# Transformer block combining delta-rule recurrence, causal attention and feed-forward layer

A Trainium2 kernel in Tile, and a series of changes to it. Each change is traced through the code, then its result is given.

The kernel normalises and transposes `x` into a high and low float32r pair `hT`, and forms most projections by three matmuls per product, spilling them to DRAM tiles. Generators such as `gate`, `norms`, `pre_pair`, `merge` and the `unit_` functions interleave the projections with a chunked delta-rule recurrence over 64-row chunks. Attention follows in 128-row query blocks: `at_s` forms negated scores plus `stripT`, takes the row minimum and exponentiates, `at_t` transposes, and `at_v` multiplies by the values. The output mix then fills the `HB` blocks and the sums `T1` to `T4` for a feed-forward product computed with seven block products in place of eight. Tiles share slots by tag, and the framework derives the semaphores from each tile's reads and writes.

## The kernel

This version passes the check below. Parts that the changes do not touch are left out, as marked.

~~~python
import math
import numpy as np
import concourse.bass as bass
import concourse.tile as tile
from concourse import mybir
F32 = mybir.dt.float32
F32R = mybir.dt.float32r
I32 = mybir.dt.int32
AF = mybir.ActivationFunctionType
OP = mybir.AluOpType
AX = mybir.AxisListType
PSUM = bass.MemoryType.PSUM
DRAM = bass.MemoryType.DRAM
P = 128
S = 1024
D = 1024
KB = D // P
NH = 8
DH = 64
CH = 64
DFF = 4 * D
NORM_EPS = 1e-6
GN_EPS = 64e-5
MAGIC = 0x5F3759DF
DECAY = 0.5 * math.exp(-0.5)
NEG = 1e30
WAIT = {'mrg1.0': 26.0, 'mrg1.3': 4.0, 'mrg2.0': 15.5, 'mrg3.0': 19.5, 'vo3_1': 10.5, 'pre1.0': 12.5, 'e0': 14.5, 'mrg0.0': 29.5, 'vo0_1': 18.5, 'pre3.0': 7.0, 'ab0': 13, 'ab1': 3.0, 'norm3': 3, 'norm2': 7.5, 'vo1_0': 6, 'pre0.0': 6.5, 'vo0_0': 13.0, 'mrg1.2': 5.0, 'vo2_1': 9.5, 'pre2.0': 9.0, 'vo1_1': 6.5, 'vo2_0': 8.0, 'vo3_0': 12.0, 'mrg3.1': 3.5, 'e2': 2, 'c2.2': 1, 'pre1.3': 4, 'T4': 1, 'mrg3.3': 1, 'e4': 1.0, 'VU3': 5.5, 'c3.1': 4.0, 'c6.2': 1.5, 'EO1_1': 1, 'PE4': 4.5, 'e1.0': 2.5, 'e5': 2.5, 'pre2': 0, 'EO0_1': 2, 'e6.0': 0, 'VU7': 1.5, 'ab0.0': 1.5, 'T5': 1, 'e7': 6, 'VU1': 6, 'ab5.0': 4, 'e6': 1.0, 'c4.0': 1, 'EO4_0': 11.0, 'e5.0': 0, 'ab2.0': 2.5, 'c1.1': 2.0, 'e3': 2.0, 'EO5_1': 11.5, 'VU4': 6.0, 'c1.2': 1, 'ab4': 0, 'e7.0': 0.5, 'EO5_0': 2.5, 'c5.2': 1, 'c2.1': 2.5, 'T1': 5, 'ab3': 0, 'pre1': 0, 'pre2.1': 0, 'mrg2.2': 4, 'c0': 2, 'EO2_1': 6, 'e1': 0, 'X0': 2.0, 'w0': 1.75, 't0': 0.75, 'T0.0': 0.5, 'X1': 2.25, 'w1': 0, 't1': 0.75, 'T1.0': 0.5, 'V0': 1.25, 'X2': 4.25, 'w2': 1.75, 't2': 0.75, 'T2.0': 0.5, 'X3': 4.25, 'w3': 1.75, 't3': 0.75, 'T3.0': 0, 'V1': 1.25, 'X4': 0, 'w4': 2.25, 't4': 2, 'T4.0': 0, 'S4.0': 1.5, 'X5': 2.5, 'w5': 1.75, 't5': 0.75, 'T5.0': 0, 'S5.0': 1.5, 'V2': 1.25, 'X6': 1.75, 'w6': 1.75, 't6': 2.75, 'T6.0': 2.75, 'S6.0': 1.5, 'X7': 3.25, 'w7': 0, 't7': 0.75, 'T7.0': 0, 'S7.0': 3.5, 'V3': 1.25, 'X8': 2.0, 'w8': 1.75, 't8': 1.25, 'T8.0': 0.5, 'X9': 5.0, 'w9': 1.75, 't9': 0, 'T9.0': 0.5, 'V4': 1.25, 'X10': 2.25, 'w10': 0, 't10': 0.75, 'T10.0': 0.5, 'X11': 4.25, 'w11': 2.25, 't11': 0.75, 'T11.0': 0.5, 'V5': 4.25, 'X12': 0, 'w12': 1.75, 't12': 2, 'T12.0': 1.0, 'S12.0': 1.5, 'X13': 2.5, 'w13': 0, 't13': 0.75, 'T13.0': 2.75, 'S13.0': 1.5, 'V6': 1.25, 'X14': 2.75, 'w14': 2.75, 't14': 0.75, 'T14.0': 0.75, 'S14.0': 3.5, 'X15': 2.75, 'w15': 1.75, 't15': 2.75, 'T15.0': 0, 'S15.0': 1.5, 'V7': 1.25, 'X16': 2.0, 'w16': 1.75, 't16': 0.75, 'T16.0': 0.5, 'X17': 3.0, 'w17': 1.75, 't17': 3.0, 'T17.0': 1.5, 'V8': 1.25, 'X18': 4.25, 'w18': 3.75, 't18': 0.75, 'T18.0': 0.5, 'X19': 0.25, 'w19': 1.75, 't19': 0.75, 'T19.0': 0.5, 'V9': 1.25, 'X20': 2.5, 'w20': 3.25, 't20': 0.75, 'T20.0': 0.5, 'S20.0': 1.5, 'X21': 2.5, 'w21': 1.75, 't21': 3.75, 'T21.0': 0.75, 'S21.0': 1.5, 'V10': 1.25, 'X22': 2.75, 'w22': 1.75, 't22': 0.75, 'T22.0': 0.75, 'S22.0': 1.5, 'X23': 2.75, 'w23': 4.75, 't23': 0.75, 'T23.0': 0.25, 'S23.0': 1.5, 'V11': 1.25, 'X24': 1.5, 'w24': 1.25, 't24': 0.75, 'T24.0': 0.5, 'X25': 2.25, 'w25': 1.75, 't25': 0.75, 'T25.0': 0.5, 'V12': 3.75, 'X26': 2.25, 'w26': 1.75, 't26': 2.75, 'T26.0': 0.5, 'X27': 2.25, 'w27': 1.75, 't27': 0.75, 'T27.0': 0.5, 'V13': 1.25, 'X28': 2.5, 'w28': 1.75, 't28': 1.25, 'T28.0': 1.0, 'S28.0': 1.5, 'X29': 2.5, 'w29': 0, 't29': 0.75, 'T29.0': 0.25, 'S29.0': 2.0, 'V14': 1.25, 'X30': 5.75, 'w30': 1.75, 't30': 3.75, 'T30.0': 0.75, 'S30.0': 1.5, 'X31': 3.25, 'w31': 1.75, 't31': 0.75, 'T31.0': 0.75, 'S31.0': 1.5, 'V15': 1.25, 'S26': 0.5, 'S23': 0, 'mrg2.1': 4, 'PE6': 4, 'VU6': 1.5, 'S10': 5, 'ab6.0': 3, 'c5.0': 1, 'T6': 4.5, 'EO2_0': 1.5, 'VT0.0': 0.5, 'S30': 4, 'c7.1': 2.0, 'e4.0': 3, 'EO3_1': 0, 'T3': 0, 'VT3.0': 1.5, 'c4.1': 1, 'S24': 3, 'EO7_0': 0, 'S12': 2.5, 'ab1.0': 4}
PRI = (300, 600, 3500, 2500)
PC_GPRE, PC_GFFN, PC_GATT, PC_MU, PC_MUL = 0, 8, 16, 20, 32
PC_W0, PC_A0, PC_KK, PC_KA, PC_RK, PC_N = 34, 38, 42, 46, 50, 54
CC_ID, CC_BONE, CC_MASK, CC_MK32, CC_MN, CC_N = 0, 128, 130, 258, 322, 386
def hybrid_kernel(tc, x, par, cst, strip, win, wup_lora, gup, gnwb, grow, wout, wup, wdown, out, dbg=None):
    nc = tc.nc
    PE, V, A, G = nc.tensor, nc.vector, nc.scalar, nc.gpsimd
    dbg = dbg or {}
    def mm(o, lhsT, rhs, start=True, stop=True):
        return PE.matmul(o, lhsT, rhs, start=start, stop=stop, skip_group_check=True)
    def mm_h(o, lhsT, rhs, start=True, stop=True):
        for s_ in range(2):
            last = mm(o[64 * s_:64 * s_ + 64], lhsT[:, 64 * s_:64 * s_ + 64], rhs, start, stop)
        return last
    def tr_h(o, src, idn):
        for s_ in range(2):
            PE.transpose(o[64 * s_:64 * s_ + 64], src[:, 64 * s_:64 * s_ + 64], idn)
    def mm3(o, lh, ll, rh, rl, start, stop):
        mm(o, lh, rh, start, False)
        mm(o, ll, rh, False, False)
        mm(o, lh, rl, False, stop)
    with (
        tc.tile_pool(name="const", bufs=1) as cp,
        tc.tile_pool(name="stage", bufs=2) as stg,
        tc.tile_pool(name="small", bufs=2) as sm,
        tc.tile_pool(name="psum", bufs=2, space=PSUM) as ps,
        tc.tile_pool(name="dram", bufs=1, space=DRAM) as dp,
        tc.tile_pool(name="top", bufs=1, side="right") as tp,
    ):
        top = tp.tile([P, 56], F32, name="top")
        nc.gpsimd.memset(top[0:1, 0:1], 0.0)
        eps = cp.tile([P, 32], F32, name="eps")[:, 0:1]
        c = cp.tile([P, CC_N], F32, name="cst")
        pr = cp.tile([P, PC_N], F32, name="par")
# ... lines 62 to 64 left out
        def rsqrt(y, xin, n, nm, tg=""):
            p = xin.shape[0]
            ti = sm.tile([P, 16], I32, name=f"rsi_{nm}", tag="rsi" + tg)[:p, :n]
            m = sm.tile([P, 16], F32, name=f"rsm_{nm}", tag="rsm" + tg)[:p, :n]
            V.tensor_scalar(ti, xin.bitcast(I32), 1, None, op0=OP.logical_shift_right)
            V.tensor_scalar(y.bitcast(I32), ti, -1, MAGIC, op0=OP.mult, op1=OP.add)
            for _ in range(3):
                V.tensor_tensor(m, y, y, OP.mult)
                V.scalar_tensor_tensor(m, m, -0.5, xin, OP.mult, OP.mult)
                V.scalar_tensor_tensor(y, m, 1.5, y, OP.add, OP.mult)
        V.memset(eps, NORM_EPS)
        eps1 = cp.tile([P, 1], F32, name="eps1")
        A.activation(eps1, eps, AF.Sqrt)
        def rstd1(y, ssum, nm):
            n = ssum.shape[1]
            sq_, v_, m = (sm.tile([P, 2], F32, name=f"r1{c_}_{nm}", tag="r1" + c_, bufs=4)[:, :n] for c_ in "svm")
            A.activation(sq_, ssum, AF.Sqrt, scale=1.0 / D, bias=eps)
            V.tensor_scalar(v_, ssum, -0.5 / D, -0.5 * NORM_EPS, op0=OP.mult, op1=OP.add)
            V.reciprocal(y, sq_)
            V.tensor_tensor(m, y, y, OP.mult)
            V.tensor_tensor(m, m, v_, OP.mult)
            V.scalar_tensor_tensor(y, m, 1.5, y, OP.add, OP.mult)
        r_d = dp.tile([S, 512], F32, name="r_d")
        a_d = dp.tile([S, 512], F32, name="a_d")
        g_d = dp.tile([S, 512], F32, name="g_d")
        x_d = dp.tile([S, D], F32, name="x_d")
        u_d = [dp.tile([P, 16 * 512], F32, name=f"u_d{i}") for i in range(7)]
        t_d = dp.tile([2, 512, S], F32, name="t_d")
        zs_d = dp.tile([24, P, S], F32, name="zs_d")
        ar_d = dp.tile([8, P, 2, 4, P], F32, name="ar_d")
        bk_d = dp.tile([8, P, 2, 4, P], F32, name="bk_d")
        qk_d = dp.tile([8, 2, P, S], F32, name="qk_d")
        v_d = dp.tile([S, 512], F32, name="v_d")
        vc_d = dp.tile([S, 512], F32, name="vc_d")
        n_d = [dp.tile([32, 4160], F32, name=f"n_d{i}") for i in range(2)]
        z_d = [dp.tile([32, 4160], F32, name=f"z_d{i}") for i in range(2)]
        zp_d = dp.tile([8, 64, 2, 4, 2, 64], F32, name="zp_d")
        left = tc.tile_pool(name="hT", bufs=1)
        hpool = left.__enter__()
        hT = hpool.tile([P, 2, KB, S], F32R, name="hT", tag="big")
        ev_ctx = tc.tile_pool(name="ev", bufs=2)
        evp = ev_ctx.__enter__()
        def gcopy(dst, src):
            G.tensor_scalar(dst, src, 1.0, 0.0, op0=OP.mult, op1=OP.add)
        def load_w(src, nm, E=nc.sync):
            raw = stg.tile([P, KB, P], F32, name=f"wr_{nm}", tag="wr", bufs=3)
            E.dma_start(raw, src)
            hi = stg.tile([P, KB, P], F32R, name=f"wh_{nm}", tag="wh")
            lo = stg.tile([P, KB, P], F32R, name=f"wl_{nm}", tag="wl")
            A.activation(hi, raw, AF.Copy)
            return raw, hi, lo
        wslab = lambda i: win[i].rearrange("p (k m) -> p k m", k=KB)
        def proj_mm(nm, hf, hi, lo):
            pz = ps.tile([P, 512], F32, name=f"z_{nm}_{hf}", tag="z")
            ts = slice(hf * 512, hf * 512 + 512)
            for k in range(KB):
                mm3(pz, hi[:, k, :], lo[:, k, :], hT[:, 0, k, ts], hT[:, 1, k, ts], k == 0, k == KB - 1)
            return pz
        def proj(nm, blk, evac):
            raw, hi, lo = load_w(wslab(blk), nm)
            V.tensor_tensor(lo, raw, hi.bitcast(F32), OP.subtract)
            for hf in range(2):
                evac(hf, proj_mm(nm, hf, hi, lo))
        l0_ctx = tc.tile_pool(name="lora0", bufs=1, side="right")
        l0 = l0_ctx.__enter__()
        mu1 = cp.tile([P, 14], F32, name="mu1")
        zl = l0.tile([P, S], F32, name="zl")
        z2 = l0.tile([32, S + 64], F32, name="z2")[:, 0:S + 1]
        with tc.tile_pool(name="xin", bufs=1, side="right") as xp:
            ss = cp.tile([P, 8], F32, name="ss0")
            rstd = cp.tile([P, 8], F32, name="rstd0")
            xs = {}
            def load_x(t):
                xs[t] = xp.tile([P, D], F32, name=f"x{t}")
                nc.sync.dma_start(xs[t], x[t * P:(t + 1) * P, :])
            def stat_x(u):
                for t in (2 * u, 2 * u + 1):
                    sq = xp.tile([P, D], mybir.dt.bfloat16, name=f"xsq{t}", tag="sq")
                    A.activation(sq, xs[t], AF.Square, accum_out=ss[:, t:t + 1])
                rstd1(rstd[:, 2 * u:2 * u + 2], ss[:, 2 * u:2 * u + 2], f"x{u}")
                for t in (2 * u, 2 * u + 1):
                    V.tensor_scalar(xs[t], xs[t], rstd[:, t:t + 1], None, op0=OP.mult)
            def turn_x(u):
                tt = slice(u * 256, u * 256 + 256)
                for q in range(4):
                    tag = "wwabcyww"[4 * (u % 2) + q]
                    pt = ps.tile([P, 2, 256], F32, name=f"xT{u}_{q}", tag=tag, bufs=2 if tag == "w" else 1)
# ... lines 152 to 159 left out
            def shift_evac(dst, pz, hf, mu, mu_1, carry, o=0):
                A.activation(dst[:, o:o + 512], pz, AF.Copy, scale=mu_1)
                if hf == 0:
                    V.tensor_scalar(carry, pz[:, 511:512], mu, None, op0=OP.mult)
                else:
                    V.tensor_tensor(dst[:, o:o + 1], dst[:, o:o + 1], carry, OP.add)
                V.scalar_tensor_tensor(dst[:, o + 1:o + 512], pz[:, 0:511], mu, dst[:, o + 1:o + 512], OP.mult, OP.add)
# ... lines 167 to 180 left out
            cl = sm.tile([P, 1], F32, name="carl", tag="carry")
            V.memset(z2[:, 0:1], 0.0)
            def low1(hf):
                shift_evac(zl, proj_mm("L1", hf, hi1, lo1), hf, pr[:, PC_MUL:PC_MUL + 1], mu1[:, 12:13], cl, hf * 512)
            def low2(hf):
                pz = ps.tile([P, 512], F32, name=f"z_L2_{hf}", tag="z")
                ts = slice(hf * 512, hf * 512 + 512)
                for k in range(KB):
                    for q in range(2):
                        mm(pz, hi2[:, k, :], hT[:, q, k, ts], k == 0 and q == 0, k == KB - 1 and q == 1)
                zt = xp.tile([32, 512], F32, name=f"zt{hf}", tag="zt")
                A.activation(zt, pz[32:64, :], AF.Copy)
                V.tensor_tensor(z2[:, 1 + hf * 512:513 + hf * 512], pz[0:32, :], zt, OP.add)
            pz = ps.tile([P, 512], F32, name="z_L1_0", tag="z")
            def low1_0(u):
                ts = slice(u * 256, u * 256 + 256)
                for k in range(KB):
                    mm3(pz[:, ts], hi1[:, k, :], lo1[:, k, :], hT[:, 0, k, ts], hT[:, 1, k, ts], k == 0, k == KB - 1)
# ... lines 199 to 212 left out
            scanm = l0.tile([P, S], F32, name="scanm")
            G.memset(scanm, 1.0)
            G.memset(scanm[:, 0:S:64], 0.0)
            lur = l0.tile([P, 2, 512], F32, name="lur")
            for r in range(4):
                nc.sync.dma_start(lur[32 * r:32 * r + 32], wup_lora)
            luh = l0.tile([P, 2, 512], F32R, name="luh")
            LU = l0.tile([P, 2, 512], F32R, name="LU")
# ... lines 221 to 223 left out
            zero = l0.tile([P, 576], F32, name="zero")[:, 0:520]
# ... lines 225 to 229 left out
            TW = l0.tile([P, S], F32R, name="TW")
            TA = l0.tile([P, S], F32R, name="TA")
            th = l0.tile([32, S], F32, name="th")
            xa0 = l0.tile([32, S], F32, name="xa0")
# ... lines 234 to 241 left out
        w0h = cp.tile([P, 8], F32, name="w0h")
        V.tensor_scalar(w0h, pr[:, PC_W0:PC_W0 + 8], 0.5, None, op0=OP.mult)
        ka2 = cp.tile([P, 8], F32, name="ka2")
# ... lines 245 to 247 left out
        mk32 = cp.tile([P, 64], I32, name="mk32")
        V.tensor_copy(mk32, c[:, CC_MK32:CC_MK32 + 64])
        lp_ctx = tc.tile_pool(name="lora", bufs=1, side="right")
        lp = lp_ctx.__enter__()
        tr_ctx = tc.tile_pool(name="tr", bufs=1)
        trp = tr_ctx.__enter__()
        ghl = trp.tile([P, 4, 512], F32R, name="ghl", tag="TR1")
        gh, gl = ghl[:, 0], ghl[:, 1]
        gr = lp.tile([P, 512], F32, name="gr")
# ... lines 257 to 259 left out
        sgs = trp.tile([P, 2, S], F32R, name="sgs", tag="TR0")
        sgh, sgl = sgs[:, 0], sgs[:, 1]
        def lora():
            out_ = []
            sg = lp.tile([P, S], F32, name="sg")
# ... lines 265 to 275 left out
            for b in range(4):
                for q, T_ in ((0, TW), (1, TA)):
                    tl2 = lp.tile([P, S], F32, name=f"tl{b}_{q}", tag="tl2", bufs=2)
                    for hf in range(2):
                        pw = ps.tile([P, 512], F32, name=f"pw_{b}_{q}_{hf}", tag="w")
                        mm(pw, LU[:, q, b * P:(b + 1) * P], T_[:, hf * 512:hf * 512 + 512])
                        A.activation(tl2[:, hf * 512:hf * 512 + 512], pw, AF.Tanh, scale=0.5, bias=w0h[:, 4 * q + b:4 * q + b + 1])
                    if q == 0:
                        V.tensor_scalar(tl2, tl2, 1.0, None, op0=OP.add)
                        cm = lp.tile([P, S], F32, name=f"cm{b}", tag="cm")
# ... lines 286 to 293 left out
        def gate():
            for t in range(8):
                pg = ps.tile([P, 512], F32, name=f"g{t}", tag="w")
                tt = slice(t * P, (t + 1) * P)
                mm3(pg, sgh[:, tt], sgl[:, tt], gh, gl, True, True)
                go = evp.tile([P, 512], F32, name=f"go{t}", tag="ev", bufs=4)
                A.activation(go, pg, AF.Copy)
                nc.scalar.dma_start(g_d[t * P:(t + 1) * P, :], go)
                yield 0.7, 0.7
        def d_full(d, h):
            v = d[h * 16:h * 16 + 16]
            return bass.AP(tensor=v.tensor, offset=v.offset, ap=[[64, 64], [4160, 16], [1, 64]])
        def d_blk(d):
            v = d[0:32]
            return bass.AP(tensor=v.tensor, offset=v.offset, ap=[[1040, P], [64, 16], [1, 16]])
        R = {}
# ... lines 310 to 314 left out
        def t5(name, tag, bufs=1):
            return R["p"].tile([P, 512], F32, name=name, tag=tag, bufs=bufs)
        def bank(name, tag, shape=(P, 8, 64), bufs=1):
            return ps.tile(list(shape), F32, name=name, tag=tag, bufs=bufs)
        def norms(p):
            pst = bank(f"pst{p}", "a", (P, 512))
            for f in range(2):
                k_ = KR[4 + p, f]
                sq = t5(f"sq{p}_{f}", "Rt", 2)
                A.activation(sq, k_, AF.Square, scale=pr[:, PC_KK + p:PC_KK + p + 1])
                for t in range(4):
                    mm(pst[:, 8 * f + 2 * t:8 * f + 2 * t + 2], sq[:, t * P:(t + 1) * P], bone)
            n1 = sm.tile([P, 16], F32, name=f"n1_{p}", tag="n1")
            n2 = N2[p] = sm.tile([P, 16], F32, name=f"n2_{p}", tag="n2")
            V.tensor_scalar(n1, pst[:, 0:16], 1e-24, None, op0=OP.max)
            rsqrt(n2, n1, 16, f"kk{p}", "k")
            yield 2.0, 4.0
        def load_pair(p):
            IN[p] = [R["p"].tile([P, 4, 512], F32, name=f"in{p}_{f}", tag="T1", bufs=2) for f in range(2)]
            for f in range(2):
                for i in range(2):
                    nc.sync.dma_start(IN[p][f][:, i], t_d[i, p * P:(p + 1) * P, 512 * f:512 * f + 512])
            yield 0.0, 0.0
        def pre_pair(p):
# ... lines 339 to 349 left out
            N = Ns[p] = R["p"].tile([P, 16, 64], F32, name=f"N{p}", tag="N", bufs=2)
            AB, Pts = [], []
            for f in range(2):
                k_, cum, tha, r_ = T[f]
                Pt = R["p"].tile([P, 576], F32, name=f"P{p}_{f}", tag=("P", "gw0")[f])[:, 0:520].rearrange("p (a b) -> p a b", b=65)
# ... lines 355 to 358 left out
            for f in range(2):
# ... lines 360 to 363 left out
                ar = R["p"].tile([P, 8, 2, 64], F32, name=f"ar{p}_{f}", tag="HV", bufs=2)
                bk = R["p"].tile([P, 8, 2, 64], F32, name=f"bk{p}_{f}", tag=("AR", "K3")[f])
                AB.append((ar, bk))
                V.tensor_tensor(ar[:, :, 0, :], c8(kk), Pt[:, :, 0:64], OP.mult)
                V.scalar_tensor_tensor(kk, tha, 1.0, kk, OP.add, OP.mult)
                V.tensor_tensor(bk[:, :, 0, :], c8(kk), c8(cum), OP.mult)
                pN = bank(f"pN{p}_{f}", "w", bufs=2)
                for cc in range(8):
                    for h in range(2):
                        mm(pN[own[h], cc], bk[own[h], cc, 0, :], ar[own[h], cc, 0, :])
                V.tensor_tensor(N[:, 8 * f:8 * f + 8], pN, maskn.unsqueeze(1).to_broadcast([P, 8, 64]), OP.mult)
                yield 1.0, (3.0, 2.5)[f]
            for h in range(2):
                nc.sync.dma_start(d_full(n_d[p % 2], h), N[own[h]])
            for f in range(2):
                k_, cum, tha, r_ = T[f]
# ... lines 380 to 390 left out
            for f in range(2):
                for t in range(4):
                    mm(pb[:, 8 * f + 2 * t:8 * f + 2 * t + 2], T[f][3][:, t * P:(t + 1) * P], bone)
            V.tensor_copy(BON[:, :, p, :], pb[:, 0:16].rearrange("p (t h) -> p t h", h=2))
            yield 1.8, 1.0, f"B{p}"
            for f, (ar, bk) in enumerate(AB):
                for d, src in ((ar_d, ar), (bk_d, bk)):
                    for c_ in range(2):
# ... lines 399 to 401 left out
        def subst(p):
            nd, zd = n_d[p % 2], z_d[p % 2]
            Gp, Zp = (R["p"].tile([P, 320], F32, name=f"{nm}{p}", tag=nm)[:, 0:272] for nm in ("G", "Zt"))
# ... lines 405 to 410 left out
            tmp = R["p"].tile([P, 512], F32, name=f"tmp{p}", tag="HX")
# ... lines 412 to 417 left out
            tm = sm.tile([P, 12, 8], F32, name=f"tm{p}", tag="tm", bufs=1)[:, 0:8]
# ... lines 419 to 428 left out
        def merge(p):
            N, zd = Ns.pop(p), z_d[p % 2]
            t16 = lambda nm, tag, bufs=1: R["p"].tile([P, 16, 64], F32, name=f"{nm}{p}", tag=tag, bufs=bufs)
            Z, X, W = t16("Z", "Z"), t16("X", "VU"), t16("W", "Zq", 2)
# ... lines 433 to 436 left out
            for f in range(2):
                fs = slice(8 * f, 8 * f + 8)
                pu = bank(f"qu1_{p}_{f}", "bc"[f])
                for cc in range(8):
                    for h in (0, 64):
                        mm(pu[h:h + 64, cc], N[h:h + 64, 8 * f + cc], X[h:h + 64, 8 * f + cc])
                A.activation(W[:, fs], pu, AF.Copy)
            yield 2.4, 1.5
            for f in range(2):
                fs = slice(8 * f, 8 * f + 8)
                pu = bank(f"qu2_{p}_{f}", "bc"[f])
                for cc in range(8):
                    for h in (0, 64):
                        mm(pu[h:h + 64, cc], W[h:h + 64, 8 * f + cc], Z[h:h + 64, 8 * f + cc])
                V.copy_predicated(Z[:, fs], mk32.unsqueeze(1).to_broadcast([P, 8, 64]), pu)
            V.transpose(fl(X), fl(Z))
            yield 2.4, 4.0
            pu = bank(f"qu3_{p}", "b", (P, 16, 32))
            for cc in range(16):
                for h in (0, 64):
# ... lines 457 to 471 left out
        def unit_ld(n):
            if n in (2, 4, 6):
                ar, k3 = (R["p"].tile([P, 16, 64], F32, name=f"{nm}{n}", tag="N", bufs=2).rearrange("p (c q s) m -> p c q s m", c=2, q=4)
                          for nm in ("AR", "K3"))
            else:
                ar, k3 = (R["p"].tile([P, 2, 4, 2, 64], F32, name=f"{nm}{n}", tag=nm) for nm in ("AR", "K3"))
# ... lines 478 to 482 left out
        def unit_zl(n):
            ZP[n] = R["p"].tile([64, 16, 64], F32, name=f"Zp{n}", tag="Zq", bufs=2)
            nc.sync.dma_start(fl(ZP[n]), zp_d[n].rearrange("r c q h m -> r (c q h m)"))
            yield 0.0, 3.5
        def unit_ab(n, st):
            sm2 = lambda t: t.rearrange("p s m -> p (s m)")
            ar, k3 = IN.pop(n)
            T1 = R["p"].tile([P, 2, 4, 2, 2, 64], F32, name=f"T1_{n}", tag="T1", bufs=2)
# ... lines 491 to 514 left out
        def unit_e(n, st):
            T2 = R["TR"][n % 2]
            Zp = ZP.pop(n)
            for c_ in range(2):
                E = bank(f"E{n}_{c_}", "ab"[c_], (P, 4, 128))
# ... lines 520 to 524 left out
        def unit_hv(n):
            HVs[n] = R["p"].tile([P, 2, 8, 64], F32, name=f"HV{n}", tag="HV", bufs=2)
            for c_ in range(2):
                nc.sync.dma_start(fl(HVs[n][hi, c_]), vc_d[n * P + 64 * c_:n * P + 64 * c_ + 64, :])
            if n == 0:
                G.memset(HVs[0][lo, 0], 0.0)
            yield 0.0, 0.0
        def unit_vu(n):
            VUs[n] = R["p"].tile([P, 2, 8, 64], F32, name=f"VU{n}", tag=("VU", "Z")[n % 2])
            for c_ in range(2):
                nc.sync.dma_start(fl(VUs[n][hi, c_]), vc_d[n * P + 64 * c_:n * P + 64 * c_ + 64, :])
            yield 0.0, 0.0
        def unit_c(n):
            T1, T2 = st.pop(n)
            HV = HVs[n]
            Y = Ys[n] = t5(f"Y{n}", "Y", 2)
            for c_ in range(2):
                O = bank(f"O{n}_{c_}", "cy"[c_])
# ... lines 543 to 551 left out
                VU = VUs[n]
# ... lines 553 to 562 left out
        def unit_g(n):
            if n == 0:
                R["gwb"] = [R["p"].tile([P, 512], F32, name=f"gw{q}", tag=f"gw{q}") for q in range(2)]
# ... lines 566 to 572 left out
            Y = Ys.pop(n)
            ysq = t5(f"ysq{n}", "ysq")
            A.activation(ysq, Y, AF.Square)
            vr = sm.tile([P, 8], F32, name=f"vr{n}", tag="vr")
            rs = sm.tile([P, 8], F32, name=f"rs{n}", tag="rs")
# ... lines 578 to 589 left out
        def v_out(p, hf):
# ... lines 591 to 594 left out
            mv = sm.tile([P, 8], F32, name=f"mv{p}_{hf}", tag="mv")
            V.tensor_reduce(mv, pv, axis=AX.X, op=OP.add)
            V.tensor_scalar(mv, mv, 1.0 / DH, None, op0=OP.mult)
            vt = evp.tile([P, 512], F32, name=f"vt{p}_{hf}", tag="ev", bufs=4)
            vc = evp.tile([P, 512], F32, name=f"vc{p}_{hf}", tag="ev", bufs=4)
# ... lines 600 to 606 left out
        def proj_spill(nm, i, shift):
            last = [None]
            def ev(hf, pz):
                hs_ = slice(hf * 512, hf * 512 + 512)
                if 12 <= i < 20:
                    sc = -0.125 if i < 16 else 1.0
                    zh, zl_ = (evp.tile([P, 512], F32R, name=f"ev{c_}_{nm}_{hf}", tag="ev", bufs=4) for c_ in "hl")
# ... lines 614 to 618 left out
                zt_ = evp.tile([P, 512], F32, name=f"ev_{nm}_{hf}", tag="ev" if i >= 8 else "kr", bufs=4 if i >= 8 else 8)
                if shift:
                    if hf == 0:
                        last[0] = sm.tile([P, 1], F32, name=f"car_{nm}", tag="carry")
# ... lines 623 to 632 left out
        def slabs(todo, done):
            def pick():
                j = next((j for j, t in enumerate(todo) if t[3] is None or t[3] in done), None)
                if j is None:
                    return None
                u = todo.pop(j)
                raw, hi_, lo_ = load_w(wslab(2 + u[1]), u[0], A)
                for q in (slice(0, 4), slice(4, 8)):
                    V.tensor_tensor(lo_[:, q], raw[:, q], hi_[:, q].bitcast(F32), OP.subtract)
                return u, hi_, lo_
            nxt = None
            while todo or nxt:
# ... lines 645 to 651 left out
                for hf in range(2):
                    pz = ps.tile([P, 512], F32, name=f"z_{nm}_{hf}", tag="z")
# ... lines 654 to 697 left out
        def open_units():
            lp_ctx.__exit__(None, None, None)
            l0_ctx.__exit__(None, None, None)
            R["ctx"] = tc.tile_pool(name="rwkv", bufs=1, side="right")
            R["p"] = R["ctx"].__enter__()
            R["PcL"] = R["p"].tile([64, 16, 4, 2], F32, name="PcL")
            R["BON"] = R["p"].tile([P, 8, 4, 2], F32, name="BON")
            yield 0.0, 0.0
        def open_tr():
            R["TR"] = [trp.tile([P, 2, 4, 2, 2, 64], F32, name=f"TR{i}", tag=f"TR{i}") for i in range(2)]
            for i in range(2):
                G.memset(R["TR"][i][hi].rearrange("p c q h s m -> p (c q h) s m")[:, :, 1, :], 0.0)
            yield 0.0, 0.0
# ... lines 711 to 745 left out
        ev_ctx = tc.tile_pool(name="ev2", bufs=2)
        evp = ev_ctx.__enter__()
        w2_ctx = tc.tile_pool(name="w2", bufs=4, side="right")
        w2p = w2_ctx.__enter__()
        at_ctx = tc.tile_pool(name="attn", bufs=2, side="right")
        ap_ = at_ctx.__enter__()
        sq4 = cp.tile([P, 4, 8], F32, name="sq4")
        sa = cp.tile([P, 5, 8], F32, name="sa")[:, 0:2]
        stripT = ap_.tile([P, S], F32, name="stripT", bufs=1)
        nc.sync.dma_start(stripT, strip)
        at, sx, pts, pos, aset = {}, {}, {}, {}, {0: ap_}
        TO = [0, 4, 1, 5, 2, 6, 3, 7]
        def at_load(p):
            at[p] = QS, KH, KL = [], [], []
            for h in range(2):
                hs_ = slice(64 * h, 64 * h + 64)
                for L, nm, q, js in ((QS, "qs", p, (0, 1)), (KH, "kh", 4 + p, (0, 0)), (KL, "kl", 4 + p, (1, 1))):
                    t = aset[p % 2].tile([P, S], F32R, name=f"{nm}{p}_{h}", tag=f"{nm}{h}", bufs=1)
                    for d in range(2):
                        nc.sync.dma_start(t[own[d]].bitcast(F32), qk_d[q, js[d], hs_, :])
                    L.append(t)
        def at_vt(p):
            vT = ap_.tile([P, S], F32, name=f"vT{p}", tag="raw", bufs=1)
            nc.sync.dma_start(vT, zs_d[20 + p])
            Vt = at[p, "v"] = ap_.tile([P, 8, P], F32, name=f"Vt{p}", tag="Vt", bufs=1)
            for q in range(2):
                pt = ps.tile([P, 4, P], F32, name=f"vt{p}_{q}", tag="ca"[q], bufs=1)
                for t in range(4):
                    PE.transpose(pt[:, t], vT[:, (4 * q + t) * P:(4 * q + t + 1) * P], ident)
                A.activation(Vt[:, 4 * q:4 * q + 4, :], pt, AF.Copy)
        def at_s(p, i, h):
            QS, KH, KL = at[p]
            w = P * (i + 1)
            if (p, "den") not in at:
                at[p, "den"] = sm.tile([P, 8, 2], F32, name=f"den{p}", tag="den")
                at[p, "rden"] = sm.tile([P, 8, 2], F32, name=f"rden{p}", tag="rden")
            Sx = sx[p, i, h] = ap_.tile([P, S], F32, name=f"S{p}_{i}_{h}", tag="Sx", bufs=3)
            mn = sm.tile([P, 2], F32, name=f"mn{p}_{i}_{h}", tag="mn", bufs=4)
            nbk = 1 if w <= 512 else 2
            for k in range(nbk):
                lo, hi = 512 * k, min(w, 512 * k + 512)
                pS = ps.tile([P, 512], F32, name=f"pS{p}_{i}_{h}_{k}", tag="wz"[k] if p > 0 or TO.index(i) > 4 else "w")
                for q in range(2):
                    mm(pS[:, :hi - lo], QS[h][:, i * P:(i + 1) * P], (KH, KL)[q][h][:, lo:hi], q == 0, q == 1)
                so = S - w + lo
                V.tensor_tensor_reduce(Sx[:, lo:hi], pS[:, :hi - lo], stripT[:, so:so + hi - lo], 1.0,
                                       3e38 if k == 0 else mn[:, 0:1], OP.add, OP.min, accum_out=mn[:, k:k + 1])
            A.activation(Sx[:, :w], Sx[:, :w], AF.Exp, scale=-1.0, bias=mn[:, nbk - 1:nbk], accum_out=at[p, "den"][:, i, h:h + 1])
        def at_t(p, i, h):
            Sx = sx.pop((p, i, h))
            PT = pts[p, i, h] = ap_.tile([P, 8, P], F32, name=f"PT{p}_{i}_{h}", tag="PT", bufs=6)
            for k in range(1 if i < 4 else 2):
                nb_ = min(4, i + 1 - 4 * k)
                pt = ps.tile([P, 4, P], F32, name=f"pT{p}_{i}_{h}_{k}", tag="ac"[k], bufs=1)
# ... lines 800 to 805 left out
        def at_v(p, i0):
            Vt = at[p, "v"]
            if i0 == 0:
                pos[p] = [ps.tile([P, 4, 2, 64], F32, name=f"po{p}_{qg}", tag="by"[qg], bufs=1) for qg in range(2)]
            for i in TO[i0:i0 + 2]:
                for h in range(2):
                    PT = pts.pop((p, i, h))
# ... lines 813 to 816 left out
        def at_out(p, qg):
# ... lines 818 to 820 left out
            ao = ap_.tile([P, 4, 2, 64], F32, name=f"ao{p}_{qg}", tag="ao", bufs=1)
# ... lines 822 to 825 left out
            sqa = ap_.tile([P, 4, P], F32, name=f"sqa{p}_{qg}", tag="sqa", bufs=1)
            A.activation(sqa, ao.rearrange("p t h c -> p t (h c)"), AF.Square)
            V.tensor_reduce(sq4[:, p, 4 * qg:4 * qg + 4], sqa, axis=AX.X, op=OP.add)
        WO = {}
        def load_wo(k, pool, tag):
            raw = stg.tile([P, D], F32, name=f"wo{k}", tag="wr", bufs=3)
            nc.sync.dma_start(raw, wout[k * P:(k + 1) * P, :])
            w = WO[k] = pool.tile([P, 2, D], F32R, name=f"WO{k}", tag=tag, bufs=4)
# ... lines 834 to 840 left out
        M = {}
        def open_mix():
            ev_ctx.__exit__(None, None, None)
            left.__exit__(None, None, None)
            M["tc"] = tc.tile_pool(name="tcomb", bufs=1)
            M["tp"] = M["tc"].__enter__()
            M["yc"] = tc.tile_pool(name="mixy", bufs=2)
            M["yp"] = M["yc"].__enter__()
            M["ac"] = tc.tile_pool(name="attn1", bufs=1)
            aset[1] = M["ac"].__enter__()
        BF = mybir.dt.bfloat16
        ORD = [0, 4, 1, 5, 2, 6, 3, 7]
        def half_t(t, m, g, tag):
            pt = ps.tile([P, 4, P], F32, name=f"mxt{g}{t}", tag=tag, bufs=2 if tag in "zw" else 1)
            for j in range(4):
                PE.transpose(pt[:, j], m[:, j * P:(j + 1) * P], ident)
            mx = stg.tile([P, 2, 4, P], F32R, name=f"mx{g}{t}", tag="wh" if g == "r" else "wl")
            A.activation(mx[:, 0], pt, AF.Copy)
            V.tensor_tensor(mx[:, 1], pt, mx[:, 0].bitcast(F32), OP.subtract)
            return mx
        def half_r(t, tag):
            m = w2p.tile([P, 512], F32, name=f"mr{t}", tag="mr", bufs=1)
            nc.sync.dma_start(m, r_d[t * P:(t + 1) * P, :])
            return half_t(t, m, "r", tag)
        def half_a(t, tag):
            m = M["mp"].tile([P, 512], F32, name=f"ma{t}", tag="ma")
            nc.sync.dma_start(m, a_d[t * P:(t + 1) * P, :])
            A.activation(m, m, AF.Copy, scale=sa[:, 1, t:t + 1])
            return half_t(t, m, "a", tag)
        def half_mm(t, pm, mx, k0, first, last):
            for n in range(2):
                ns = slice(n * 512, n * 512 + 512)
                for k in range(4):
                    w = WO[k0 + k]
                    mm3(pm[n], mx[:, 0, k], mx[:, 1, k], w[:, 0, ns], w[:, 1, ns], first and k == 0, last and k == 3)
        def mix_x1(t, pm, y=None):
            tt = slice(t * P, (t + 1) * P)
            xt = stg.tile([P, D], F32, name=f"xr{t}", tag="wr", bufs=3)
            nc.sync.dma_start(xt, x[tt, :])
            st = sm.tile([P, 8], F32, name=f"st{t}", tag="st", bufs=4)
            jm = mp.tile([P, D], BF, name=f"jm{t}", tag="jh", bufs=1)[:, 0:512]
            if y is None:
                y = M["yp"].tile([P, D], F32, name=f"y{t}", tag="y")
# ... lines 884 to 897 left out
            jh = mp.tile([P, D], BF, name=f"jh{t}", tag="jh", bufs=1)
            A.activation(jh, y, AF.Square, accum_out=st[:, 5:6])
            rstd1(st[:, 6:7], st[:, 5:6], f"h{t}")
            yg = mp.tile([P, D], F32, name=f"yg{t}", tag="yg")
# ... lines 902 to 904 left out
        def mix_h2(t, yg, between=None):
# ... lines 906 to 909 left out
            for q in range(2):
                pt.append(ps.tile([P, 4, P], F32, name=f"h2t{t}_{q}", tag="cy"[q], bufs=1))
# ... lines 912 to 915 left out
            if h == 0:
                for q in range(2):
                    last = V.tensor_tensor(HB[q, 0][:, 1, :, qs], pt[q], HB[q, 0].bitcast(F32)[:, 0, :, qs], OP.subtract)
                return last
            B11, B21 = HB[0, 0].bitcast(F32), HB[1, 0].bitcast(F32)
            V.tensor_tensor(f(T1), pt[0], B11[:, 0, :, qs], OP.subtract)
            V.tensor_tensor(f(T1), f(T1), B11[:, 1, :, qs], OP.subtract)
            V.tensor_tensor(f(T2), pt[1], f(T1), OP.subtract)
            if between:
                between()
            V.tensor_tensor(HB[1, 1][:, 1, :, qs], pt[1], HB[1, 1].bitcast(F32)[:, 0, :, qs], OP.subtract)
            V.tensor_tensor(f(T3), f(T2), B11[:, 0, :, qs], OP.subtract)
            V.tensor_tensor(f(T3), f(T3), B11[:, 1, :, qs], OP.subtract)
            V.tensor_tensor(f(T4), B21[:, 0, :, qs], f(T2), OP.subtract)
            V.tensor_tensor(f(T4), B21[:, 1, :, qs], f(T4), OP.add)
        def pm_new(t, tags):
            return [ps.tile([P, 512], F32, name=f"pm{t}_{n}", tag=tags[n], bufs=2 if tags[n] in "zw" else 1) for n in range(2)]
# ... lines 933 to 935 left out
        def r_ahead(i, keep):
# ... lines 937 to 949 left out
            part[i] = M["yp"].tile([P, D], F32, name=f"y{ORD[i]}", tag="y")
# ... lines 951 to 953 left out
        LEAD = 28
        WOM = {17: 4, 19: 5, 33: 6, 35: 7, 37: 0, 49: 1, 51: 2, 53: 3}
# ... lines 956 to 958 left out
        step = lambda m: (m // 16, TO[m % 16 // 2], m % 2)
# ... lines 960 to 1001 left out
        mix_ctx = tc.tile_pool(name="mix", bufs=2)
        mp = M["mp"] = mix_ctx.__enter__()
        gpM = mp.tile([P, D], F32, name="gpM", bufs=1)
        nc.sync.dma_start(gpM, grow[1:2, :].to_broadcast([P, D]))
        gF = mp.tile([P, D], F32, name="gF", bufs=1)
# ... lines 1007 to 1013 left out
        h2_ctx = tc.tile_pool(name="h2", bufs=1, side="right")
        h2p = h2_ctx.__enter__()
        HB = {(q, h): h2p.tile([P, 2, 4, 512], F32R, name=f"HB{q}{h}") for q, h in ((0, 0), (1, 0), (1, 1))}
        T2, T1, T3, T4 = (h2p.tile([P, 4, 512], F32, name=f"T{k}", tag="T", bufs=5) for k in (2, 1, 3, 4))
# ... lines 1018 to 1035 left out
        NPR = 16
        XT, YT, ZT = "zzww", "ab", "cy"
        op2 = lambda w, o: tuple((w[q] if isinstance(w, list) else w[:, q])[:, o * 512:o * 512 + 512].rearrange("p (k m) -> p k m", k=4) for q in range(2))
        def bank(nm, tag):
            return ps.tile([P, 512], F32, name=nm, tag=tag, bufs=2 if tag in "zw" else 1)
        def split_w(raw, nm, E=V, pool=None):
            w = (pool or w2p).tile([P, 2, D], F32R, name=f"wo{nm}", tag="w2" if pool is None else "wx", bufs=4 if pool is None else 3)
            n = raw.shape[1]
            A.activation(w[:, 0, 0:n], raw, AF.Copy)
            E.tensor_tensor(w[:, 1, 0:n], raw, w[:, 0, 0:n].bitcast(F32), OP.subtract)
            return w
        def up_raw(cb, nm):
            raw = stg.tile([P, D], F32, name=f"wr_up{nm}", tag="wr", bufs=3)
            nc.sync.dma_start(raw, wup[cb])
            return raw
        def up_rest(j, r1, r2):
            s21 = stg.tile([P, D], F32, name=f"s21_{j}", tag="wh")
            s34 = stg.tile([P, D], F32, name=f"s34_{j}", tag="wl")
# ... lines 1054 to 1062 left out
        def prod(pz, a, b, start):
            for k in range(4):
                mm3(pz, a[0][:, k], a[1][:, k], b[0][:, k], b[1][:, k], start and k == 0, k == 3)
        HQ = {k: (v[:, 0], v[:, 1]) for k, v in HB.items()}
        XB, s1s, c11 = {}, {}, {}
        def up_first(j, w):
            XB[j] = bank(f"X{j}", XT[j % 4])
            prod(XB[j], op2(w, 0), HQ[0, 0], True)
            y = bank(f"Y{j}", "w" if j == 2 else YT[j % 2])
            prod(y, op2(w, 1), HQ[1, 0], True)
            s1s[j] = y
# ... lines 1074 to 1079 left out
        TS = {k: [t] for k, t in ((2, T2), (1, T1), (3, T3), (4, T4))}
        early_, late = slice(0, 384), slice(384, 512)
        for k, v in TS.items():
            v.append(tp.tile([P, 4, 512], F32R, name=f"T{k}h", tag="woA", bufs=4))
            A.activation(v[1][:, :, early_], v[0][:, :, early_], AF.Copy)
        def t_low(k, qs, E):
            raw, hi, lo = TS[k]
            E.tensor_tensor(lo[:, :, qs], raw[:, :, qs], hi.bitcast(F32)[:, :, qs], OP.subtract)
        new_low = lambda k: TS[k].append(h2p.tile([P, 4, 512], F32R, name=f"T{k}l", tag="T", bufs=5))
# ... lines 1089 to 1093 left out
        W1[2] = [stg.tile([P, D], F32R, name=f"w12{q}", tag=("wh", "wl")[q]) for q in range(2)]
        A.activation(W1[2][0], raw, AF.Copy)
        V.tensor_tensor(W1[2][1], raw, W1[2][0].bitcast(F32), OP.subtract)
        def t2_late():
            A.activation(TS[2][1][:, :, late], T2[:, :, late], AF.Copy)
            t_low(2, late, V)
# ... lines 1100 to 1105 left out
        HT = {k: v[1:] for k, v in TS.items()}
# ... lines 1107 to 1110 left out
        with tc.tile_pool(name="ffn", bufs=1) as fp:
            def evac(nm, src, add=None):
                u = fp.tile([P, 512], F32, name=f"u{nm}", tag="uq", bufs=8)
                r = fp.tile([P, 512], F32, name=f"r{nm}", tag="r", bufs=2)
# ... lines 1115 to 1120 left out
            def keep(nm, src):
                s = fp.tile([P, 512], F32, name=nm, tag="cp", bufs=3)
                A.activation(s, src, AF.Copy)
                return s
            def spill(i, j, t):
                nc.sync.dma_start(u_d[i][:, j * 512:j * 512 + 512], t)
            def first_out(j):
                s1 = keep(f"s1_{j}", XB[j])
                return evac(f"11_{j}", s1s[j], s1)
            def up_last(j, ws, c11):
                X = XB[j]
                s2, s1, s3, s4, a22 = ws
                prod(X, s2, HT[2], False)
                Z = bank(f"Z{j}", ZT[j % 2])
# ... lines 1135 to 1144 left out
                S = [fp.tile([P, 512], F32, name=f"S{k}_{j}", tag="uq", bufs=8) for k in (1, 2, 3, 4)]
# ... lines 1146 to 1174 left out
        with tc.tile_pool(name="ffd", bufs=1) as fp:
            gpF = fp.tile([P, D], F32, name="gpF")
            E1, E2, E3 = ([fp.tile([P, 512], F32, name=f"E{k}_{q}") for q in range(4)] for k in (1, 2, 3))
            st = fp.tile([P, 8, 8], F32, name="stF")
            TK1, TK2 = ([fp.tile([P, 2, 512], F32, name=f"TK{k}_{g}") for g in range(8)] for k in (1, 2))
            def wq(nm, F_, Dh, g, r=None, tag="wh"):
                if r is None:
                    r = stg.tile([P, 2, 512], F32, name=nm, tag=tag)
                nc.sync.dma_start(r, wd4[:, 2 * g:2 * g + 2, F_, Dh * 512:Dh * 512 + 512])
                return r
# ... lines 1185 to 1212 left out
            def group(i, g):
                ur = stg.tile([P, D], F32, name=f"ur{i}_{g}", tag="wr", bufs=3)
                nc.sync.dma_start(ur, u_d[i][:, g * 1024:g * 1024 + 1024])
                wr = w_raw(i, g).rearrange("p a b -> p (a b)")
                return split_w(ur, f"u{i}_{g}"), split_w(wr, f"w{i}_{g}", pool=None if i == 0 and g < 2 else fp)
            def down(pb, i, gs, start, last):
                ops = [group(i, g) for g in gs]
                for q in range(4):
# ... lines 1221 to 1226 left out
            def square(src, t, n):
                jk = fp.tile([P, 512], mybir.dt.bfloat16, name=f"jf{t}_{n}", tag="jf", bufs=1)
                A.activation(jk, src, AF.Square, accum_out=st[:, t, n:n + 1])
            def load_x1(t):
                xt = fp.tile([P, D], F32, name=f"xf{t}", tag="xf", bufs=4)
                nc.sync.dma_start(xt, x_d[t * P:(t + 1) * P, :])
                return xt
            def final(t, c, xt):
                V.tensor_tensor(st[:, t, 2:3], st[:, t, 0:1], st[:, t, 1:2], OP.add)
                rstd1(st[:, t, 3:4], st[:, t, 2:3], f"f{t}")
                for n in range(2):
                    ns = slice(n * 512, n * 512 + 512)
                    V.scalar_tensor_tensor(xt[:, ns], c[n], st[:, t, 3:4], xt[:, ns], OP.mult, OP.add)
                    nc.sync.dma_start(out[t * P:(t + 1) * P, ns], xt[:, ns])
            gn = (gpF[:, 0:512], gpF[:, 512:1024])
            XB_ = [bank(f"dX{q}", "zzab"[q]) for q in range(4)]
            YB_ = [bank(f"dY{q}", "wwcy"[q]) for q in range(4)]
            for s, (i, bx) in enumerate(((0, "X"), (1, "Y"), (2, "X"), (3, "Z"), (4, "X"), (5, "Z"), (6, "X"))):
                if i == 1:
                    nc.sync.dma_start(gpF, grow[3:4, :].to_broadcast([P, D]))
                if i == 3:
                    YB_ = [bank(f"dZ{q}", "wwcy"[q]) for q in range(4)]
# ... lines 1249 to 1260 left out
                for q in range(4):
# ... lines 1262 to 1267 left out
                    elif i in (1, 4, 5):
# ... lines 1269 to 1272 left out
                        G.tensor_tensor(e, e, gn[n], OP.mult)
# ... lines 1274 to 1281 left out
def host_layout(inp):
# ... lines 1283 to 1309 left out
    cst[:, CC_MK32:CC_MK32 + 64] = np.tile(m32, (2, 1))
    cst[:, CC_MN:CC_MN + 64] = np.tile((s_ < t_) * -0.5, (2, 1))
# ... lines 1312 to 1317 left out
    blocks = [tile_w(w[:, 3072:3200]), tile_w(np.tile(w[:, 3200:3232], (1, 4))), tile_w(w[:, 1536:3072]), tile_w(w[:, :1536])]
# ... lines 1319 to 1327 left out
_INS = ["x", "par", "cst", "strip", "win", "wup_lora", "gup", "gnwb", "grow", "wout", "wup", "wdown"]
def kernel(**inputs):
# ... lines 1330 to 1334 left out
    for name in _INS:
        a = np.ascontiguousarray(t[name])
        arrays[f"in_{name}_dram"] = a
        args.append(nc.dram_tensor(f"in_{name}_dram", a.shape, mybir.dt.from_np(a.dtype), kind="ExternalInput").ap())
    args.append(nc.dram_tensor("out_0_dram", (S, D), F32, kind="ExternalOutput").ap())
# ... lines 1340 to 1344 left out
~~~

## The check

Each version is built for the chip and then run in the instruction-level simulator with its race detector on. The run must end, and the outputs must be finite and agree with the reference within bounds. A version can fail by a data race (a PSUM bank conflict among them), a semaphore race, a deadlock, NaN or inf, wrong values, a read of memory that it has not written, or a refusal by the build. The simulator fills memory that was never written with NaN and refuses most reads of bytes that still belong to an earlier tile. Tile gives a tile its slot at its first write; tiles of one tag take their slots in the order in which the code first writes them, while other ready work may be reordered; a deadlock over slots is found when the kernel is built.

## Change 1, to the kernel above

~~~diff
--- before.py
+++ after.py
@@ -764,6 +764,8 @@
                     for d in range(2):
                         nc.sync.dma_start(t[own[d]].bitcast(F32), qk_d[q, js[d], hs_, :])
                     L.append(t)
+                if (p, h) == (0, 0):
+                    nc.sync.dma_start(stripT, strip)
         def at_vt(p):
             vT = ap_.tile([P, S], F32, name=f"vT{p}", tag="raw", bufs=1)
             nc.sync.dma_start(vT, zs_d[20 + p])
@@ -915,19 +917,16 @@
                 A.activation(HB[q, h][:, 0, :, qs], pt[q], AF.Copy)
             if h == 0:
                 for q in range(2):
+                    A.activation(f((T3, T4)[q]), pt[q], AF.Copy)
                     last = V.tensor_tensor(HB[q, 0][:, 1, :, qs], pt[q], HB[q, 0].bitcast(F32)[:, 0, :, qs], OP.subtract)
                 return last
-            B11, B21 = HB[0, 0].bitcast(F32), HB[1, 0].bitcast(F32)
-            V.tensor_tensor(f(T1), pt[0], B11[:, 0, :, qs], OP.subtract)
-            V.tensor_tensor(f(T1), f(T1), B11[:, 1, :, qs], OP.subtract)
+            V.tensor_tensor(f(T1), pt[0], f(T3), OP.subtract)
             V.tensor_tensor(f(T2), pt[1], f(T1), OP.subtract)
             if between:
                 between()
             V.tensor_tensor(HB[1, 1][:, 1, :, qs], pt[1], HB[1, 1].bitcast(F32)[:, 0, :, qs], OP.subtract)
-            V.tensor_tensor(f(T3), f(T2), B11[:, 0, :, qs], OP.subtract)
-            V.tensor_tensor(f(T3), f(T3), B11[:, 1, :, qs], OP.subtract)
-            V.tensor_tensor(f(T4), B21[:, 0, :, qs], f(T2), OP.subtract)
-            V.tensor_tensor(f(T4), B21[:, 1, :, qs], f(T4), OP.add)
+            V.tensor_tensor(f(T3), f(T2), f(T3), OP.subtract)
+            V.tensor_tensor(f(T4), f(T4), f(T2), OP.subtract)
         def pm_new(t, tags):
             return [ps.tile([P, 512], F32, name=f"pm{t}_{n}", tag=tags[n], bufs=2 if tags[n] in "zw" else 1) for n in range(2)]
         pe_order = tc.manual_schedule(engines={mybir.EngineType.PE})
~~~

The change adds a `stripT` load inside `at_load(0)` beside the existing one, and has `mix_h2` save `pt` in `T3` and `T4` in the first half so later differences use those copies. Two things are to be checked: whether `at_s` reads `stripT` only after both loads have landed, and whether `T3` and `T4` hold the matching first-half `qs` columns when the second half reads and overwrites them.

`stripT` is a single tile with `bufs=1`, and both `nc.sync.dma_start(stripT, strip)` lines write all of its 128 x 1024 elements from the same source. The second one runs in `at_load` for `(p, h) == (0, 0)`. `at_s` takes `QS, KH, KL` from `at[p]`, which `at_load(p)` fills, so its reads are traced after both loads. The second load is a write after a write and the reduce a read after a write, so the derived waits hold each behind the one before.

In the first half, `A.activation(f((T3, T4)[q]), pt[q], AF.Copy)` puts `pt[0]` in `T3` and `pt[1]` in `T4`, beside the write of the same 128 columns `qs` of `HB[q, 0]`. `ORD` lists 0 before 4, 1 before 5, and so on. In the second half `T1` reads `T3` first; only then does `V.tensor_tensor(f(T3), f(T2), f(T3), OP.subtract)` replace it element by element. `T4` likewise becomes the saved block minus `T2`.

Verdict: it passes the check.

Result: the version passed the check.

## Change 2, on top of change 1

~~~diff
--- before.py
+++ after.py
@@ -75,11 +75,11 @@
         V.memset(eps, NORM_EPS)
         eps1 = cp.tile([P, 1], F32, name="eps1")
         A.activation(eps1, eps, AF.Sqrt)
-        def rstd1(y, ssum, nm):
+        def rstd1(y, ssum, nm, more=eps, more_v=-0.5 * NORM_EPS):
             n = ssum.shape[1]
             sq_, v_, m = (sm.tile([P, 2], F32, name=f"r1{c_}_{nm}", tag="r1" + c_, bufs=4)[:, :n] for c_ in "svm")
-            A.activation(sq_, ssum, AF.Sqrt, scale=1.0 / D, bias=eps)
-            V.tensor_scalar(v_, ssum, -0.5 / D, -0.5 * NORM_EPS, op0=OP.mult, op1=OP.add)
+            A.activation(sq_, ssum, AF.Sqrt, scale=1.0 / D, bias=more)
+            V.tensor_scalar(v_, ssum, -0.5 / D, more_v, op0=OP.mult, op1=OP.add)
             V.reciprocal(y, sq_)
             V.tensor_tensor(m, y, y, OP.mult)
             V.tensor_tensor(m, m, v_, OP.mult)
@@ -752,7 +752,6 @@
         sq4 = cp.tile([P, 4, 8], F32, name="sq4")
         sa = cp.tile([P, 5, 8], F32, name="sa")[:, 0:2]
         stripT = ap_.tile([P, S], F32, name="stripT", bufs=1)
-        nc.sync.dma_start(stripT, strip)
         at, sx, pts, pos, aset = {}, {}, {}, {}, {0: ap_}
         TO = [0, 4, 1, 5, 2, 6, 3, 7]
         def at_load(p):
@@ -917,10 +916,11 @@
                 A.activation(HB[q, h][:, 0, :, qs], pt[q], AF.Copy)
             if h == 0:
                 for q in range(2):
-                    A.activation(f((T3, T4)[q]), pt[q], AF.Copy)
                     last = V.tensor_tensor(HB[q, 0][:, 1, :, qs], pt[q], HB[q, 0].bitcast(F32)[:, 0, :, qs], OP.subtract)
                 return last
-            V.tensor_tensor(f(T1), pt[0], f(T3), OP.subtract)
+            B11, B21 = HB[0, 0].bitcast(F32), HB[1, 0].bitcast(F32)
+            V.tensor_tensor(f(T1), pt[0], B11[:, 0, :, qs], OP.subtract)
+            V.tensor_tensor(f(T1), f(T1), B11[:, 1, :, qs], OP.subtract)
             V.tensor_tensor(f(T2), pt[1], f(T1), OP.subtract)
             if between:
                 between()
@@ -955,7 +955,9 @@
         for _ in range(LEAD):
             next(rest, None)
         hi_pri = lambda: tc.high_priority(offset=PRI[3])
-        step = lambda m: (m // 16, TO[m % 16 // 2], m % 2)
+        def step(m):
+            m = {1: 2, 2: 1}.get(m, m)
+            return m // 16, TO[m % 16 // 2], m % 2
         with hi_pri():
             at_load(0)
             at_s(*step(0))
@@ -1231,11 +1233,18 @@
                 nc.sync.dma_start(xt, x_d[t * P:(t + 1) * P, :])
                 return xt
             def final(t, c, xt):
-                V.tensor_tensor(st[:, t, 2:3], st[:, t, 0:1], st[:, t, 1:2], OP.add)
-                rstd1(st[:, t, 3:4], st[:, t, 2:3], f"f{t}")
+                if t < 4:
+                    V.tensor_tensor(st[:, t, 2:3], st[:, t, 0:1], st[:, t, 1:2], OP.add)
+                    rstd1(st[:, t, 3:4], st[:, t, 2:3], f"f{t}")
+                else:
+                    rstd1(st[:, t, 3:4], st[:, t, 0:1], f"f{t}", st[:, t, 4:5], st[:, t, 5:6])
                 for n in range(2):
                     ns = slice(n * 512, n * 512 + 512)
-                    V.scalar_tensor_tensor(xt[:, ns], c[n], st[:, t, 3:4], xt[:, ns], OP.mult, OP.add)
+                    if n and 4 <= t < 7:
+                        A.activation(c[n], c[n], AF.Copy, scale=st[:, t, 3:4])
+                        G.tensor_tensor(xt[:, ns], c[n], xt[:, ns], OP.add)
+                    else:
+                        V.scalar_tensor_tensor(xt[:, ns], c[n], st[:, t, 3:4], xt[:, ns], OP.mult, OP.add)
                     nc.sync.dma_start(out[t * P:(t + 1) * P, ns], xt[:, ns])
             gn = (gpF[:, 0:512], gpF[:, 512:1024])
             XB_ = [bank(f"dX{q}", "zzab"[q]) for q in range(4)]
@@ -1269,6 +1278,9 @@
                         t, n = {1: (q, 0), 4: (4 + q, 1), 5: (q, 1)}[i]
                         V.tensor_tensor(e, pb[q], e, OP.add)
                         square(e, t, n)
+                        if i == 4:
+                            V.tensor_scalar(st[:, t, 4:5], st[:, t, 1:2], 1.0 / D, NORM_EPS, op0=OP.mult, op1=OP.add)
+                            V.tensor_scalar(st[:, t, 5:6], st[:, t, 4:5], -0.5, None, op0=OP.mult)
                         G.tensor_tensor(e, e, gn[n], OP.mult)
                         if i == 5:
                             final(t, (E1[q], E2[q]), x1s[t])
~~~

The change keeps only the `at_load` copy of the `stripT` load, restores the `HB`-based difference for `T1`, swaps two attention steps, and precomputes part of the norm for `final`. Two things are to be checked: whether `at_t` and `at_v` find each `Sx` and `PT` under the swapped `step`, and whether `final` gets the full sum from `st` columns 0, 4 and 5 and SBUF operands for `G.tensor_tensor`.

`step` now gives `(0, 0, 0)`, `(0, 4, 0)`, `(0, 0, 1)`, `(0, 4, 1)` for its first four numbers. `sx` and `pts` are keyed by `(p, i, h)`, and `at_v(0, 0)` pops just these four, so the keys agree. For `final`, column 4 is the second half's sum over `D` plus `NORM_EPS` and column 5 is -0.5 times that; with column 0 they give the full mean and its negative half. The `n` = 1 operand already passes through `G.tensor_tensor(e, e, gn[n], OP.mult)`, and `xt` is an `fp` tile, so both lie in SBUF.

`mix_h2` decides. The deleted `A.activation(f((T3, T4)[q]), pt[q], AF.Copy)` was what filled `T3` and `T4` in the first half. `T1` is formed from `B11` again, but `V.tensor_tensor(f(T3), f(T2), f(T3), OP.subtract)` stays. `T3` gets its slot at this very instruction, which reads it before writing it. Pool `"h2"` lies on the right side, where `"attn"` lay, so the bytes carry an earlier tile's contents. The `T4` line has the same fault and comes after. A chip would also compute with stale data.

Verdict: it reads memory that it has not written, or goes out of bounds.

Result: the version read memory that it had not written, or went out of bounds.

~~~text
RuntimeError: Attempt to read data for sbuf tensor T3_7308 (id: 775) accessed memory that's potentially conflicting with
  - vT3_6782 (line 769, 
~~~

## Change 3, on top of change 1

~~~diff
--- before.py
+++ after.py
@@ -323,7 +323,7 @@
                 sq = t5(f"sq{p}_{f}", "Rt", 2)
                 A.activation(sq, k_, AF.Square, scale=pr[:, PC_KK + p:PC_KK + p + 1])
                 for t in range(4):
-                    mm(pst[:, 8 * f + 2 * t:8 * f + 2 * t + 2], sq[:, t * P:(t + 1) * P], bone)
+                    mm_h(pst[:, 8 * f + 2 * t:8 * f + 2 * t + 2], sq[:, t * P:(t + 1) * P], bone)
             n1 = sm.tile([P, 16], F32, name=f"n1_{p}", tag="n1")
             n2 = N2[p] = sm.tile([P, 16], F32, name=f"n2_{p}", tag="n2")
             V.tensor_scalar(n1, pst[:, 0:16], 1e-24, None, op0=OP.max)
@@ -764,8 +764,6 @@
                     for d in range(2):
                         nc.sync.dma_start(t[own[d]].bitcast(F32), qk_d[q, js[d], hs_, :])
                     L.append(t)
-                if (p, h) == (0, 0):
-                    nc.sync.dma_start(stripT, strip)
         def at_vt(p):
             vT = ap_.tile([P, S], F32, name=f"vT{p}", tag="raw", bufs=1)
             nc.sync.dma_start(vT, zs_d[20 + p])
~~~

The change computes the `norms` column sums with `mm_h`, two 64-column halves per product, and drops the `stripT` load in `at_load`, leaving the earlier one. Two things are to be checked: whether the two halves together write every partition of `pst[:, 0:16]` with the right sums before `n1` is formed, and whether the remaining load fills `stripT` before `at_s` first reads it.

`mm_h` calls `mm` twice: columns 0 to 63 of the `sq` slice give output partitions 0 to 63, and columns 64 to 127 give partitions 64 to 127. Both contract over all 128 partitions with the same `bone`, so each row gets the sum that belongs to its column of `sq`. Over two `f` and four `t` the starts `8 * f + 2 * t` run 0, 2, up to 14, so 16 matmuls cover 128 partitions by 16 columns once each. Each has `start=True`; the Trainium skill, "PSUM — Partial Sum Buffer", says this clears status bits and not data, and no element is added to later. `V.tensor_scalar(n1, pst[:, 0:16], 1e-24, None, op0=OP.max)` reads `pst` and waits for all 16.

The remaining `nc.sync.dma_start(stripT, strip)` stands directly under the `ap_.tile` call and fills all `S` columns. `at_s` reads from `so = S - w + lo` for `hi - lo` columns, ending at `S - w + hi`, which is at most `S`. That read is traced later and depends on the load, so it finds written data.

Verdict: it passes the check.

Result: the version passed the check.

## Change 4, on top of change 1

~~~diff
--- before.py
+++ after.py
@@ -955,7 +955,9 @@
         for _ in range(LEAD):
             next(rest, None)
         hi_pri = lambda: tc.high_priority(offset=PRI[3])
-        step = lambda m: (m // 16, TO[m % 16 // 2], m % 2)
+        def step(m):
+            m = {1: 2, 2: 1}.get(m, m)
+            return m // 16, TO[m % 16 // 2], m % 2
         with hi_pri():
             at_load(0)
             at_s(*step(0))
~~~

The change turns `step` into a function that exchanges steps 1 and 2, so the second query block's first head precedes the first block's second head. Two things are to be checked: whether `at_v(0, 0)` runs only after `at_t` has written all four `PT` tiles it pops, and whether the `Sx` and `PT` slots are taken and released in an order that always lets the next tile in.

`TO` begins 0, 4, so numbers 0 to 3 now give `(0, 0, 0)`, `(0, 4, 0)`, `(0, 0, 1)`, `(0, 4, 1)`; the map `{1: 2, 2: 1}` touches no other number. `at_v(0, 0)` walks `TO[0:2]` and both heads and pops these same four keys from `pts`, where `at_t` put them. One of them, `(0, 4, 1)`, is still number 3, so the group of four closes at the same step, with numbers 1 and 2 already in it. Each popped `PT` is read behind its writes through the tracked dependency.

Each step writes one `Sx` of `[P, S]` from a tag of three and one `PT` of `[P, 8, P]` from a tag of six, whatever `i` and `h` are. The exchange therefore changes neither how many slots a step takes nor how many its `at_t` and `at_v` give back. Block 4 needs two `pS` banks and block 0 one, both from `"w"` with two slots, and each is given back by its own reduce into `Sx`. The sums go to `[:, i, h:h + 1]` of `den`, separate per step.

Verdict: it passes the check.

Result: the version passed the check.

## Change 5, to the kernel above

~~~diff
--- before.py
+++ after.py
@@ -323,12 +323,18 @@
                 sq = t5(f"sq{p}_{f}", "Rt", 2)
                 A.activation(sq, k_, AF.Square, scale=pr[:, PC_KK + p:PC_KK + p + 1])
                 for t in range(4):
-                    mm(pst[:, 8 * f + 2 * t:8 * f + 2 * t + 2], sq[:, t * P:(t + 1) * P], bone)
+                    mm_h(pst[:, 8 * f + 2 * t:8 * f + 2 * t + 2], sq[:, t * P:(t + 1) * P], bone)
             n1 = sm.tile([P, 16], F32, name=f"n1_{p}", tag="n1")
             n2 = N2[p] = sm.tile([P, 16], F32, name=f"n2_{p}", tag="n2")
             V.tensor_scalar(n1, pst[:, 0:16], 1e-24, None, op0=OP.max)
             rsqrt(n2, n1, 16, f"kk{p}", "k")
-            yield 2.0, 4.0
+            yield 1.2, 4.0
+        sides = [(slice(0, P), slice(0, P), 0), (lo, hi, 1), (hi, lo, 1)]
+        def turned(pq, f, lhsT, rhs):
+            for cc in range(0, 8, 2):
+                for r in range(2):
+                    for h in range(2):
+                        mm(pq[r][own[h ^ r], 4 * f + cc // 2], lhsT[own[h], cc + r], rhs[own[h], cc + r])
         def load_pair(p):
             IN[p] = [R["p"].tile([P, 4, 512], F32, name=f"in{p}_{f}", tag="T1", bufs=2) for f in range(2)]
             for f in range(2):
@@ -367,12 +373,12 @@
                 V.tensor_tensor(ar[:, :, 0, :], c8(kk), Pt[:, :, 0:64], OP.mult)
                 V.scalar_tensor_tensor(kk, tha, 1.0, kk, OP.add, OP.mult)
                 V.tensor_tensor(bk[:, :, 0, :], c8(kk), c8(cum), OP.mult)
-                pN = bank(f"pN{p}_{f}", "w", bufs=2)
-                for cc in range(8):
-                    for h in range(2):
-                        mm(pN[own[h], cc], bk[own[h], cc, 0, :], ar[own[h], cc, 0, :])
-                V.tensor_tensor(N[:, 8 * f:8 * f + 8], pN, maskn.unsqueeze(1).to_broadcast([P, 8, 64]), OP.mult)
-                yield 1.0, (3.0, 2.5)[f]
+                pN = [bank(f"pN{p}_{f}_{r}", "w", (P, 4, 64), 2) for r in range(2)]
+                turned(pN, 0, bk[:, :, 0], ar[:, :, 0])
+                Nf = N[:, 8 * f:8 * f + 8]
+                for d, s_, r in sides:
+                    V.tensor_tensor(Nf[d, r::2], pN[r][s_], maskn[s_].unsqueeze(1).to_broadcast([s_.stop - s_.start, 4, 64]), OP.mult)
+                yield 0.7, (3.2, 2.7)[f]
             for h in range(2):
                 nc.sync.dma_start(d_full(n_d[p % 2], h), N[own[h]])
             for f in range(2):
@@ -390,9 +396,9 @@
             pb = bank(f"pb{p}", "a", (P, 512))
             for f in range(2):
                 for t in range(4):
-                    mm(pb[:, 8 * f + 2 * t:8 * f + 2 * t + 2], T[f][3][:, t * P:(t + 1) * P], bone)
+                    mm_h(pb[:, 8 * f + 2 * t:8 * f + 2 * t + 2], T[f][3][:, t * P:(t + 1) * P], bone)
             V.tensor_copy(BON[:, :, p, :], pb[:, 0:16].rearrange("p (t h) -> p t h", h=2))
-            yield 1.8, 1.0, f"B{p}"
+            yield 1.1, 1.0, f"B{p}"
             for f, (ar, bk) in enumerate(AB):
                 for d, src in ((ar_d, ar), (bk_d, bk)):
                     for c_ in range(2):
@@ -434,23 +440,19 @@
                 nc.sync.dma_start(Z[own[h]], d_full(zd, h))
             V.transpose(fl(X), fl(Z))
             yield 0.0, 4.0
+            pq = [bank(f"qu1_{p}_{r}", "bc"[r]) for r in range(2)]
             for f in range(2):
-                fs = slice(8 * f, 8 * f + 8)
-                pu = bank(f"qu1_{p}_{f}", "bc"[f])
-                for cc in range(8):
-                    for h in (0, 64):
-                        mm(pu[h:h + 64, cc], N[h:h + 64, 8 * f + cc], X[h:h + 64, 8 * f + cc])
-                A.activation(W[:, fs], pu, AF.Copy)
-            yield 2.4, 1.5
+                turned(pq, f, N[:, 8 * f:8 * f + 8], X[:, 8 * f:8 * f + 8])
+            for d, s_, r in sides:
+                A.activation(W[d, r::2], pq[r][s_], AF.Copy)
+            yield 1.3, 2.6
+            pq = [bank(f"qu2_{p}_{r}", "bc"[r]) for r in range(2)]
             for f in range(2):
-                fs = slice(8 * f, 8 * f + 8)
-                pu = bank(f"qu2_{p}_{f}", "bc"[f])
-                for cc in range(8):
-                    for h in (0, 64):
-                        mm(pu[h:h + 64, cc], W[h:h + 64, 8 * f + cc], Z[h:h + 64, 8 * f + cc])
-                V.copy_predicated(Z[:, fs], mk32.unsqueeze(1).to_broadcast([P, 8, 64]), pu)
+                turned(pq, f, W[:, 8 * f:8 * f + 8], Z[:, 8 * f:8 * f + 8])
+            for d, s_, r in sides:
+                V.copy_predicated(Z[d, r::2], mk32[d].unsqueeze(1).to_broadcast([d.stop - d.start, 8, 64]), pq[r][s_])
             V.transpose(fl(X), fl(Z))
-            yield 2.4, 4.0
+            yield 1.3, 4.7
             pu = bank(f"qu3_{p}", "b", (P, 16, 32))
             for cc in range(16):
                 for h in (0, 64):
~~~

The change routes odd-chunk products to the opposite partition half through `turned` and `sides`, with a fresh four-chunk `pN` pair per `f` pass, and uses `mm_h` for `pst` and `pb`. Two things are to be checked: whether each `pN` pair gets and frees both `"w"` slots within its pass, and whether `sides` returns every product to its own half and chunk of `N`, `W` and `Z`.

Each `f` pass makes its own pair with `bank(f"pN{p}_{f}_{r}", "w", (P, 4, 64), 2)`: 1 KiB per partition, padded to one bank each, both slots of tag `"w"`. `turned(pN, 0, bk[:, :, 0], ar[:, :, 0])` issues 16 products into positions 0 to 3, and the `V.tensor_tensor` line, run three times, reads them before the `yield`. The products need only `ar` and `bk`; the reads need the products, `maskn` and, at the first write, the slot of `N`, as the old read did. No third `"w"` tile is asked for between first write and last read, so both slots come free within the pass.

Half `h` of chunk `cc + r` lands in bank `r` at `own[h ^ r]`; `(lo, hi, 1)` and `(hi, lo, 1)` undo the crossing, and `r::2` puts position `4 * f + cc // 2` back at chunk `8 * f + cc + r` of `W` and `Z`. Both masks come from `np.tile` with `(2, 1)`, so each half carries the same one. A given bank and half receives products of one row half alone, so two row tiles never meet there, as the Trainium skill, "PSUM — Partial Sum Buffer", requires. `mm_h` fills both 64-partition halves of `pst` and `pb`.

Verdict: it passes the check.

Result: the version passed the check.
